# A change to a kernel

A Trainium2 kernel in Tile for eight cores. Each change is traced through the code before it is run; then its result is given, and at the end why.

## The inputs

From the reference program:

~~~python
D_MODEL = 1024
BATCH = 1
SEQ = 256
DEPTH = 2
MEM_LEN = 256
EPS = 1e-6
MIX_WIDTH = D_MODEL
GROUP_WIDTH = MIX_WIDTH // 4
GLA_HEADS = 4
GLA_DV = GROUP_WIDTH // GLA_HEADS
GLA_DK = GLA_DV // 2
GLA_RANK = 16
GLA_TAU = 16.0
GLA_CHUNK = 64
POOL_WINDOWS = (2, 4, 8, 16)
POOL_GROUPS = len(POOL_WINDOWS)
POOL_CG = GROUP_WIDTH // POOL_GROUPS
DSA_HEADS = 4
DSA_DH = GROUP_WIDTH // DSA_HEADS
IDX_HEADS = 8
IDX_DIM = 32
DSA_TOPK_MAX = 256
DSA_QBLOCK = 128
SGU_GROUPS = 4
SGU_CHUNK = 128
SGU_CG = GROUP_WIDTH // SGU_GROUPS
REL_BUCKETS = 32
REL_MAX_DIST = 128
XA_HEADS = 4
XA_DH = 64
D_FF = 2816
N_EXPERTS = 8
TOP_K = 2
D_FF_EXPERT = 3584
IN_SPLITS = (
    GLA_HEADS * GLA_DK, GLA_HEADS * GLA_DK, GROUP_WIDTH, GROUP_WIDTH, GLA_RANK,
    GROUP_WIDTH,
    GROUP_WIDTH, GROUP_WIDTH, GROUP_WIDTH, IDX_HEADS * IDX_DIM, IDX_DIM, IDX_HEADS,
    2 * GROUP_WIDTH,
)
IN_WIDTH = sum(IN_SPLITS)
kernel_name = 'hybrid_parallel_group_block'
F32 = jnp.float32
~~~

## The kernel

This version passes the check below. Parts that the changes do not touch are left out, as marked.

~~~python
import math
import numpy as np
import ml_dtypes
import concourse.bass as bass
from concourse import mybir
from concourse.kernels.custom_comms.mesh import (
    tile_mesh_allgather_device,
    tile_mesh_alltoall_device,
    tile_mesh_reducescatter_device,
)
G8 = [list(range(8))]
BF = mybir.dt.bfloat16
F16 = mybir.dt.float16
F32 = mybir.dt.float32
AF = mybir.ActivationFunctionType
OP = mybir.AluOpType
# ... lines 17 to 57 left out
def _pool_band():
    out = np.zeros((8, 128, 2, 128), np.float32)
    for pid in range(8):
        hf, g = pid // 4, pid % 4
        win = (2, 4, 8, 16)[g]
        for i in range(128):
            t = hf * 128 + i
            cnt = min(t + 1, win)
            for s in range(max(0, t - win + 1), t + 1):
# ... lines 67 to 69 left out
def kernel(tc, ins, outs):
# ... lines 71 to 74 left out
    anti = np.fliplr(ident).copy()
# ... lines 76 to 80 left out
    c_bf = nc.inline_tensor(cb.astype(bfn), name="c_bf")
# ... lines 82 to 84 left out
    c_f = nc.inline_tensor(np.concatenate([ident, smask, iota1], axis=1), name="c_f")
# ... lines 86 to 96 left out
    def mkpool(**kw):
        p = tc.tile_pool(**kw)
        pools.append(p)
        return p.__enter__()
    cp = mkpool(name="cp", bufs=1)
    wp = mkpool(name="wp", bufs=1)
    ap = mkpool(name="ap", bufs=1)
    pp = mkpool(name="pp", bufs=8, space=bass.MemoryType.PSUM)
    def ps(name="ps", dt=F32, cols=512, parts=128):
        return pp.tile([128, 512 if dt == F32 else 1024], dt, name=name, tag="b")
# ... lines 107 to 178 stand in the diff
    band = cp.tile([128, 2, 128], BF, name="band")
    nc.sync.dma_start(out=band[:], in_=c_band[bass.ds(pid_s, 1), :, :].rearrange("o p (a t) -> p (o a) t", a=2))
    oh = cp.tile([33, 512], BF, name="oh")
    nc.scalar.dma_start(out=oh[:], in_=c_oh[:, :])
    rb = cp.tile([33, 1], BF, name="rb")
    nc.vector.memset(rb[:], 1.0)
    nc.scalar.dma_start(out=rb[0:32, :], in_=ins["rel_bias"][:, :])
    wa2 = cp.tile([128, 2, 32], BF, name="wa2")
    nc.scalar.dma_start(out=wa2[32:48, :, :], in_=ins["gla_wa2"].rearrange("l r c -> r l c"))
    prm = cp.tile([128, 16], BF, name="prm")
    nc.vector.memset(prm[:], 0.0)
    colw = dict(ba=0, gnorm=2, pb=4, pscale=6)
    nc.scalar.dma_start(out=prm[0:32, 0:2], in_=ins["gla_ba"].rearrange("l c -> c l"))
    nc.scalar.dma_start(out=prm[0:64, 2:4], in_=ins["gla_norm"].rearrange("l c -> c l"))
    nc.scalar.dma_start(out=prm[64:128, 4:6], in_=ins["pool_b"].rearrange("l o c -> c (l o)"))
    nc.scalar.dma_start(out=prm[64:128, 6:8], in_=ins["pool_scale"].rearrange("l c -> c l"))
    prf = cp.tile([128, 16], F32, name="prf")
    nc.vector.tensor_copy(prf[:], prm[:])
    plw = cp.tile([64, 2, 64], BF, name="plw")
    nc.scalar.dma_start(out=plw[:], in_=ins["pool_w"].rearrange("l o c d -> c (l o) d"))
    lng = cp.tile([128, 2, 64], BF, name="lng")
    lnb = cp.tile([128, 2, 64], BF, name="lnb")
    nc.scalar.dma_start(out=lng[:], in_=ins["sgu_ln_g"].rearrange("l c -> (l c)").partition_broadcast(128).rearrange("p (l c) -> p l c", l=2))
    nc.scalar.dma_start(out=lnb[:], in_=ins["sgu_ln_b"].rearrange("l c -> (l c)").partition_broadcast(128).rearrange("p (l c) -> p l c", l=2))
    sgw = cp.tile([128, 2, 128], BF, name="sgw")
    nc.scalar.dma_start(out=sgw[:], in_=ins["sgu_w"].rearrange("l o t s -> t (l o) s"))
    sgb = cp.tile([1, 2, 128], BF, name="sgb")
    nc.scalar.dma_start(out=sgb[:], in_=ins["sgu_b"].rearrange("l o t -> o l t"))
    wkv = cp.tile([128, 2, 8, 64], BF, name="wkv")
    nc.scalar.dma_start(out=wkv[:], in_=ins["xa_wkv"].rearrange("l (k p) c -> p l k c", p=128))
    rtb = cp.tile([128, 8, 8], BF, name="rtb")
# ... lines 210 to 261 stand in the diff
        for l in range(2):
            nc.gpsimd.tensor_tensor(out=wg[:, l], in0=wkv[:, l], in1=bc(gains["norm_mem"][:, l, :].unsqueeze(2), [128, 8, 64]), op=OP.mult)
        for l in range(2):
            p = ps("kvk")
            for k in range(8):
                nc.tensor.matmul(p[0:64, 0:256], wg[:, l, k, :], mn_all[:, :, k, :], start=k == 0, stop=k == 7)
            nc.scalar.copy(kv_k[:, l, :], p[0:64, 0:256])
# ... lines 269 to 272 left out
            nc.scalar.copy(kv_v[:, l].rearrange("p a c -> p (a c)"), p[:, 0:128])
        kA = cp.tile([64, 8, 512], F16, name="kA")
        vA = cp.tile([128, 8, 256], F16, name="vA")
        tile_mesh_allgather_device(tc, kA[:], kv_k[:].rearrange("p l m -> p (l m)"), "R p f -> S p R f", replica_groups=G8)
        tile_mesh_allgather_device(tc, vA[:], kv_v[:].rearrange("p l a c -> p (l a c)"), "R p f -> S p R f", replica_groups=G8)
        return kA, vA
    Tb = cp.tile([128, 256], BF, name="Tb")
    def bias_prep():
        p = ps("bias")
        nc.tensor.matmul(p[0:1, 0:512], rb[0:33, :], oh[0:33, :], start=True, stop=True)
        bv = cp.tile([1, 512], BF, name="bv")
        nc.scalar.copy(bv[:], p[0:1, 0:512])
        nc.sync.dma_start(out=bias_dram[:].unsqueeze(0), in_=bv[:])
        nc.sync.dma_start(out=Tb[:, 0:128], in_=bass.AP(bias_dram, 128, [[1, 128], [1, 128]]))
        nc.sync.dma_start(out=Tb[:, 128:256], in_=bass.AP(bias_dram, (1 - hf_s) * 256, [[1, 128], [1, 128]]))
    sgT = cp.tile([128, 2, 128], BF, name="sgT")
    def sgu_prep():
        for l in range(2):
            p = ps("sgt", BF)
            nc.tensor.transpose(p[:, 0:128], sgw[:, l, :], I_b)
            nc.vector.tensor_tensor(out=sgT[:, l, :], in0=p[:, 0:128], in1=TRIU, op=OP.mult)
    m1 = ins["moe_w1"][0, 0].rearrange("(k p) f -> p k f", p=128)
    m3 = ins["moe_w3"][0, 0].rearrange("(k p) f -> p k f", p=128)
# ... lines 296 to 304 stand in the diff
            t = wp.tile([128, 8, 256], BF, name=f"mp{len(wtiles)}", tag=f"mp{len(wtiles)}")
            pace(nc.sync.dma_start(out=t[:], in_=src[:, :, 256 * i : 256 * i + 256]), after)
            wtiles.append(t[:])
    def prefetch_area(tag, n, after=None):
        big = wp.tile([128, n, 8, 256], BF, name="ma_" + tag, tag=tag)
        for j in range(n):
            src, i = pieces[len(wtiles)]
            pace(nc.sync.dma_start(out=big[:, j], in_=src[:, :, 256 * i : 256 * i + 256]), after)
            wtiles.append(big[:, j])
# ... lines 314 to 320 stand in the diff
            for k in range(8):
                if full:
                    nc.tensor.matmul(p[0:n, 0:256], win[:, k, c0 : c0 + n], hno[:, :, k, :], start=k == 0, stop=k == 7)
                else:
                    nc.tensor.matmul(p[0:n, 0:128], win[:, k, c0 : c0 + n], hh(k), start=k == 0, stop=k == 7)
            return p
        kiT = ap.tile([128, 256], F16, name="kiT")
        p = wst(128, 128, True)
        nc.scalar.copy(kiT[:], p[:, 0:256])
        qiT = ap.tile([128, 2, 128], F16, name="qiT")
        for j in range(2):
            p = wst(512 + 128 * j, 128, False)
# ... lines 333 to 341 stand in the diff
        dts = []
        for i in range(4):
            p = ps("dots")
            for j in range(2):
                nc.tensor.matmul(p[:, 256 * j : 256 * j + 256], qiT[32 * i : 32 * i + 32, j, :], kiT[32 * i : 32 * i + 32, :], start=True, stop=True)
# ... lines 347 to 353 stand in the diff
        z3 = ap.tile([128, 128], F16, name="z3")
        p = wst(256, 128, False)
        nc.scalar.copy(z3[:], p[:, 0:128])
        zt = ap.tile([128, 2, 192], F16, name="zt")
# ... lines 358 to 372 stand in the diff
        st = ap.tile([128, 6], F32, name="st")
        nc.vector.bn_stats(out=st[:], in_=gv[:])
        mv = ap.tile([128, 2], F32, name="mv")
        nc.vector.bn_aggr(out=mv[:], in_=st[:])
        rs = ap.tile([128, 1], F32, name="rs")
        act(rs[:], mv[:, 1:2], AF.Ln, bias=epsc[:])
        act(rs[:], rs[:], AF.Exp, scale=-0.5)
        vn = ap.tile([128, 64], F32, name="vn")
        nc.vector.tensor_scalar(out=vn[:], in0=gv[:, bass.ds(g_v * 64, 64)], scalar1=mv[:, 0:1], scalar2=rs[:], op0=OP.subtract, op1=OP.mult)
        nc.gpsimd.tensor_tensor(out=vn[:], in0=vn[:], in1=lng[:, l, :], op=OP.mult)
        vnb = ap.tile([128, 64], F16, name="vnb")
        nc.gpsimd.tensor_tensor(out=vnb[:], in0=vn[:], in1=lnb[:, l, :], op=OP.add)
        oo = ap.tile([128, 2, 4, 2, 32], F16, name="oo")
        def dst(rows, m, c=0):
            return oo[rows, c, :, m, :]
        def as4(a):
            return a.rearrange("p (s t) -> p s t", s=4)
# ... lines 390 to 392 left out
        pTs = ap.tile([64, 128], F16, name="pTs")
        nc.scalar.copy(pTs[:], pw[0:64, 0:128])
        py = ps("pooly")
        nc.tensor.matmul(py[64:128, 0:128], plw[:, l, :], pTs[:], start=True, stop=True)
        nc.vector.tensor_scalar(out=dst(slice(64, 128), 0), in0=as4(py[64:128, 0:128]), scalar1=prf[64:128, 4 + l : 5 + l], scalar2=prf[64:128, 6 + l : 7 + l], op0=OP.add, op1=OP.mult)
        pm = ps("sgum")
        nc.tensor.matmul(pm[64:128, 0:128], vnb[:], sgT[:, l, :], start=True, stop=False)
        nc.tensor.matmul(pm[64:128, 0:128], ONE[0:1, 0:64], sgb[:, l, :], start=False, stop=True)
        nc.vector.tensor_tensor(out=dst(slice(64, 128), 1), in0=as4(pm[64:128, 0:128]), in1=as4(gu[64:128, :]), op=OP.mult)
# ... lines 402 to 404 left out
        act(ab[:], pl[0:32, 0:256], AF.Abs, bias=prf[0:32, l : l + 1])
        act(ab[:], ab[:], AF.Exp, scale=-1.0)
        act(ab[:], ab[:], AF.Ln, bias=ONEc[0:32, :])
        la = ap.tile([32, 256], F32, name="la", tag="la")
        nc.vector.tensor_scalar(out=la[:], in0=pl[0:32, 0:256], scalar1=prf[0:32, l : l + 1], scalar2=0.0, op0=OP.add, op1=OP.min)
        nc.vector.tensor_tensor(out=la[:], in0=la[:], in1=ab[:], op=OP.subtract)
        cs = ap.tile([32, 256], F32, name="cs", tag="cs")
        nc.vector.tensor_tensor_scan(out=cs[:], data0=SMASK[0:32, :], data1=la[:], initial=0.0, op0=OP.mult, op1=OP.add)
        eb = ap.tile([32, 256], F32, name="eb")
        act(eb[:], cs[:], AF.Exp, scale=1.0 / 16)
        enb = ap.tile([32, 256], F32, name="enb")
        act(enb[:], cs[:], AF.Exp, scale=-1.0 / 16)
        qt = ap.tile([32, 128], BF, name="qt")
        nc.vector.scalar_tensor_tensor(out=qt[:], in0=z3[0:32, :], scalar=32.0 ** -0.5, in1=eb[:, 0:128], op0=OP.mult, op1=OP.mult)
        kt = ap.tile([32, 256], F32, name="kt")
        nc.vector.tensor_tensor(out=kt[:], in0=z1[0:32, :], in1=enb[:], op=OP.mult)
# ... lines 421 to 429 left out
        nc.scalar.copy(kdt[:].rearrange("p a c -> p (a c)"), pkd[:, 0:64])
# ... lines 431 to 436 left out
        nc.scalar.copy(s1[:], pkvA[0:32, 0:64])
        nc.vector.scalar_tensor_tensor(out=s1[:], in0=s1[:], scalar=eb[:, 255:256], in1=pkvB[0:32, 0:64], op0=OP.mult, op1=OP.add)
        sa = ap.tile([32, 64], F16, name="sa")
        nc.vector.tensor_scalar(out=sa[:], in0=s1[:], scalar1=HF[0:32, :], scalar2=1.0, op0=OP.mult, op1=OP.mult)
        sb = ap.tile([32, 64], F16, name="sb")
        nc.vector.scalar_tensor_tensor(out=sb[:], in0=sa[:], scalar=eb[:, 63:64], in1=pkvA[0:32, 64:128], op0=OP.mult, op1=OP.add)
        pat = ps("att")
        nc.tensor.matmul(pat[:, 0:128], kth[:], qt[:], start=True, stop=True)
        att = ap.tile([128, 128], F16, name="att")
        nc.vector.tensor_tensor(out=att[:], in0=pat[:, 0:128], in1=BLK, op=OP.mult)
# ... lines 447 to 450 left out
        osq = ap.tile([64, 128], F16, name="osq")
        act(osq[:], po[0:64, 0:128], AF.Square)
        pms = ps("glams")
        nc.tensor.matmul(pms[0:64, 0:128], ONE[0:64, 0:64], osq[:], start=True, stop=True)
        orr = ap.tile([64, 128], F32, name="orr")
        act(orr[:], pms[0:64, 0:128], AF.Ln, bias=epsc[0:64, :], scale=1.0 / 64)
        act(orr[:], orr[:], AF.Exp, scale=-0.5)
        nc.vector.tensor_tensor(out=orr[:], in0=orr[:], in1=gs[:], op=OP.mult)
        nc.vector.tensor_tensor(out=dst(slice(0, 64), 0), in0=as4(po[0:64, 0:128]), in1=as4(orr[:]), op=OP.mult)
        m8 = ap.tile([128, 8], F32, name="m8")
        cur = sc
        for r in range(8):
            nc.vector.max(out=m8[:], in_=cur[:])
            nc.vector.match_replace(out=scw[:], in_to_replace=m8[:], in_values=cur[:], imm_value=-3e30)
            cur = scw
        pen = ap.tile([128, 256], F32, name="pen", tag="cs")
        nc.vector.tensor_scalar(out=pen[:], in0=scw[:], scalar1=-2e30, scalar2=-240000.0, op0=OP.is_gt, op1=OP.mult)
# ... lines 468 to 471 left out
        nc.vector.tensor_tensor(out=lm[:], in0=plg[:, 0:256], in1=pen[:], op=OP.add)
        prob = softmax(lm[:])
        pT = ps("pT", F16)
        for a in range(2):
            nc.tensor.transpose(pT[:, 128 * a : 128 * a + 128], prob[:, 128 * a : 128 * a + 128], I_h[:])
        pTs2 = ap.tile([128, 2, 128], F16, name="pTs2")
        nc.vector.tensor_copy(pTs2[:].rearrange("p a c -> p (a c)"), pT[:, 0:256])
# ... lines 479 to 486 stand in the diff
        nc.vector.tensor_reduce(out=mx[:], in_=lg, axis=AX.X, op=OP.max)
        nc.vector.tensor_scalar(out=mx[:], in0=mx[:], scalar1=-0.125, scalar2=1.0, op0=OP.mult, op1=OP.mult)
        e = ap.tile([128, 256], F32, name="sm_e", tag="ab")
        sm = ap.tile([128, 1], F32, name="sm_s", bufs=2)
        act(e[:], lg, AF.Exp, bias=mx[:], scale=0.125, accum_out=sm[:])
        nc.vector.reciprocal(out=sm[:], in_=sm[:])
        prob = ap.tile([128, 256], F16, name="sm_p", bufs=1)
        nc.vector.tensor_scalar(out=prob[:], in0=e[:], scalar1=sm[:], scalar2=1.0, op0=OP.mult, op1=OP.mult)
        return prob
    def out_proj(oo, wout):
# ... lines 497 to 503 stand in the diff
            for g in range(4):
                for m in range(2):
                    nc.tensor.matmul(p[:, 32 * c : 32 * c + 32], wout[:, g, m, 128 * c : 128 * c + 128], osel[:, g, m, :], start=n == 0, stop=n == 7)
                    n += 1
        return nc.vector.tensor_tensor(out=hT[:].rearrange("p k t -> p (k t)"), in0=hT[:].rearrange("p k t -> p (k t)"), in1=p[:, 0:256], op=OP.add)
    def cross(l, xw, kA, vA):
        wq, wo = xw
        hq = rms(hT, gains["norm_xa"][:, l, :], "hn_xa")
        p = ps("xq")
        for h in range(4):
            for k in range(8):
                nc.tensor.matmul(p[0:64, 32 * h : 32 * h + 32], wq[:, k, 64 * h : 64 * h + 64], hq[:, k, :], start=k == 0, stop=k == 7)
        qs = ap.tile([64, 128], F16, name="xqs")
        nc.scalar.copy(qs[:], p[0:64, 0:128])
        plg = ps("xlg")
        for h in range(4):
            nc.tensor.matmul(plg[32 * h : 32 * h + 32, 0:256], qs[:, 32 * h : 32 * h + 32], kA[:, h, 256 * l : 256 * l + 256], start=True, stop=True, tile_position=(0, 32 * h))
        prob = softmax(plg[:, 0:256])
        pT = ps("xpT", F16)
        for a in range(2):
            nc.tensor.transpose(pT[:, 128 * a : 128 * a + 128], prob[:, 128 * a : 128 * a + 128], I_h[:])
        pTs = ap.tile([128, 2, 128], F16, name="xpTs")
        nc.vector.tensor_copy(pTs[:].rearrange("p a c -> p (a c)"), pT[:, 0:256])
        po = ps("xo")
        for h in range(4):
            r = slice(64 * (h % 2), 64 * (h % 2) + 64)
            c = slice(32 * (h // 2), 32 * (h // 2) + 32)
            for a in range(2):
                v = vA[:, 4 + h, 128 * l + 64 * a : 128 * l + 64 * a + 64]
                nc.tensor.matmul(po[r, c], v, pTs[:, a, 32 * h : 32 * h + 32], start=a == 0, stop=a == 1)
        os_ = ap.tile([128, 2, 32], F16, name="xos")
        nc.scalar.copy(os_[:].rearrange("p a t -> p (a t)"), po[:, 0:64])
        p = ps("xwo")
        for c in range(8):
            for a in range(2):
# ... lines 539 to 547 stand in the diff
        if eng == 0:
# ... lines 549 to 575 stand in the diff
            for j in range(2):
                c = 2 * c2 + j
                for a, n in ((0, 128), (1, 128), (2, 96)):
                    nc.tensor.matmul(p[:, 256 * j : 256 * j + 256], f2[0:n, a, 128 * c : 128 * c + 128], acts[0:n, a, :], start=a == 0, stop=a == 2)
            evac_part(part, p, c2, c2 % 2)
        return part
    bias_prep()
# ... lines 583 to 617 stand in the diff
    lgt = ap.tile([32, 8], F32, name="lgt")
    nc.vector.tensor_copy(lgt[:], pr[0:32, 0:8])
    rm8 = ap.tile([32, 8], F32, name="rm8")
    nc.vector.max(out=rm8[:], in_=lgt[:])
    nm1 = ap.tile([32, 1], F32, name="nm1")
    nc.vector.tensor_scalar(out=nm1[:], in0=rm8[:, 0:1], scalar1=-1.0, scalar2=1.0, op0=OP.mult, op1=OP.mult)
    re = ap.tile([32, 8], F32, name="re")
    act(re[:], lgt[:], AF.Exp, bias=nm1[:])
    rsel = ap.tile([32, 8], F32, name="rsel")
    rsm = ap.tile([32, 1], F32, name="rsm")
    nc.vector.scalar_tensor_tensor(out=rsel[:], in0=lgt[:], scalar=rm8[:, 1:2], in1=re[:], op0=OP.is_ge, op1=OP.mult, accum_out=rsm[:])
# ... lines 629 to 647 stand in the diff
    nc.vector.tensor_copy(mskb[:], msk[:])
    psl = ps("slot")
    nc.tensor.matmul(psl[:, 0:2], STRI, mskb[:], start=True, stop=False)
    nc.tensor.matmul(psl[:, 1:2], ONE, mskb[:, 0:1], start=False, stop=True)
    slot = ap.tile([128, 2], F32, name="slot")
    nc.vector.scalar_tensor_tensor(out=slot[:], in0=psl[:, 0:2], scalar=1.0, in1=msk[:], op0=OP.add, op1=OP.mult)
    def moe_pass(base, part, first_pass):
        sel = ap.tile([128, 2, CAP], BF, name="sel")
        selg = ap.tile([128, 2, CAP], BF, name="selg")
        for a in range(2):
            nc.vector.tensor_scalar(out=sel[:, a, :], in0=IOTA1[:, base : base + CAP], scalar1=slot[:, a : a + 1], scalar2=1.0, op0=OP.is_equal, op1=OP.mult)
            nc.vector.tensor_scalar(out=selg[:, a, :], in0=IOTA1[:, base : base + CAP], scalar1=slot[:, a : a + 1], scalar2=gate[:, a : a + 1], op0=OP.is_equal, op1=OP.mult)
        xg = ap.tile([128, 8, CAP], BF, name="xg", tag="t2c")
        for h in range(2):
            p = ps("xg")
            for k in range(4):
                for a in range(2):
                    nc.tensor.matmul(p[:, CAP * k : CAP * k + CAP], hntok[:, a, 128 * (4 * h + k) : 128 * (4 * h + k) + 128], sel[:, a, :], start=a == 0, stop=a == 1)
            d = xg[:, 4 * h : 4 * h + 4, :].rearrange("p k c -> p (k c)")
            if h == 0:
                nc.scalar.copy(d, p[:, 0:512])
            else:
                nc.vector.tensor_copy(d, p[:, 0:512])
        pg = ps("pg", BF)
        for a in range(2):
# ... lines 673 to 678 stand in the diff
            for j in range(2):
                w = wtiles[2 * (f // 2) + j]
                for k in range(8):
                    nc.tensor.matmul(p[:, CAP * j : CAP * j + CAP], w[:, k, 128 * (f % 2) : 128 * (f % 2) + 128], xg[:, k, :], start=k == 0, stop=k == 7)
            s = ap.tile([128, CAP], F32, name="msilu", bufs=3)
            act(s[:], p[:, 0:CAP], AF.Silu)
            nc.vector.tensor_tensor(out=ac[:, f, :], in0=s[:], in1=p[:, CAP : 2 * CAP], op=OP.mult)
        ys = ap.tile([128, 1024], BF, name="ys", tag="t2b")
        p0, p1 = ps("y0"), ps("y1")
        for f in range(28):
            for j, p in ((0, p0), (1, p1)):
                nc.tensor.matmul(p[:, 0:512], ac[:, f, :], w2[f][:, 512 * j : 512 * j + 512], start=f == 0, stop=f == 27)
        nc.scalar.copy(ys[:, 0:512], p0[:, 0:512])
        nc.vector.tensor_copy(ys[:, 512:1024], p1[:, 0:512])
        for c2 in range(4):
            p = ps("my")
            for j in range(2):
                c = 2 * c2 + j
                nc.tensor.matmul(p[:, 256 * j : 256 * j + 256], ys[:, 128 * c : 128 * c + 128], pgs[:], start=True, stop=True)
# ... lines 698 to 714 stand in the diff
    for p in reversed(pools):
        p.__exit__(None, None, None)
~~~

## The check

Each version is built for the chip and then run in the instruction-level simulator with its race detector on. The run must end, and the outputs must be finite and agree with the reference within bounds. A version can fail by a data race, a semaphore race, a deadlock, NaN or inf, wrong values, a read of memory that it has not written, or a refusal by the build. The simulator fills memory that was never written with NaN and refuses most reads of bytes that still belong to an earlier tile. Tile gives a tile its slot at its first write; tiles of one tag take their slots in the order in which the code first writes them, while other ready work may be reordered; a deadlock over slots is found when the kernel is built.

## Change 1, to the kernel above

~~~diff
--- before.py
+++ after.py
@@ -107,72 +107,146 @@
     pid_s = nc.sync.partition_id()
     g_s = nc.sync.snap(pid_s % 4)
     hf_s = nc.sync.snap(pid_s // 4)
-    hf_v = nc.vector.snap(nc.vector.partition_id() // 4)
-    pid_p = nc.gpsimd.partition_id()
-    hf_p = nc.gpsimd.snap(pid_p // 4)
-    g_v = nc.vector.snap(nc.vector.partition_id() % 4)
+    pid_v = nc.vector.partition_id()
+    hf_v = nc.vector.snap(pid_v // 4)
+    hf_a = nc.scalar.snap(nc.scalar.partition_id() // 4)
+    g_v = nc.vector.snap(pid_v % 4)
     xt = ap.tile([32, 1024], BF, name="xt", tag="t2a")
     nc.sync.dma_start(out=xt[:], in_=ins["x"][0])
-    mt = ap.tile([32, 1024], BF, name="mt", tag="t2b")
-    nc.scalar.dma_start(out=mt[:], in_=ins["mem"][0])
     cbt = cp.tile([128, 768], BF, name="cbt")
-    nc.scalar.dma_start(out=cbt[:], in_=c_bf[:, :])
+    nc.scalar.dma_start(out=cbt[:, 0:128], in_=c_bf[:, 0:128])
+    grow = cp.tile([72, 128], BF, name="grow")
+    for i, nm in enumerate(("norm_mix", "norm_xa", "norm_ffn", "norm_mem")):
+        nc.scalar.dma_start(out=grow[16 * i : 16 * i + 16, :], in_=ins[nm].rearrange("l (k p) -> (l k) p", p=128))
+    nc.scalar.dma_start(out=grow[64:72, :], in_=ins["final_norm"].rearrange("(k p) -> k p", p=128))
     I_b, J_b, BLK, TRIU, STRI, ONE = (cbt[:, i * 128 : (i + 1) * 128] for i in range(6))
-    I_h = cp.tile([128, 128], F16, name="I_h")
-    nc.vector.tensor_copy(I_h[:], I_b)
-    cft = cp.tile([128, 640], F32, name="cft")
-    nc.scalar.dma_start(out=cft[:], in_=c_f[:, :])
-    I_f, SMASK, IOTA1 = cft[:, 0:128], cft[:, 128:384], cft[:, 384:640]
-    gains = {}
-    for nm in ("norm_mix", "norm_xa", "norm_ffn", "norm_mem"):
-        t = cp.tile([128, 2, 8], BF, name="g_" + nm)
-        nc.scalar.dma_start(out=t[:], in_=ins[nm].rearrange("l (k p) -> p l k", p=128))
-        gains[nm] = t
-    t = cp.tile([128, 8], BF, name="g_final")
-    nc.scalar.dma_start(out=t[:], in_=ins["final_norm"].rearrange("(k p) -> p k", p=128))
-    g_final = t
     epsc = cp.tile([128, 1], F32, name="epsc")
     nc.vector.memset(epsc[:], EPS)
     ONEc = cp.tile([128, 1], F32, name="onec")
     nc.vector.memset(ONEc[:], 1.0)
+    ones_h = cp.tile([128, 128], F16, name="ones_h")
+    nc.vector.memset(ones_h[:], 1.0)
+    gT = cp.tile([128, 72], BF, name="gT")
+    gains = {nm: gT[:, 16 * i : 16 * i + 16].rearrange("p (l k) -> p l k", l=2) for i, nm in enumerate(("norm_mix", "norm_xa", "norm_ffn", "norm_mem"))}
+    g_final = gT[:, 64:72]
+    def bc(a, shape):
+        return a.to_broadcast(shape)
+    def pace(d, after):
+        for i in after if isinstance(after, (list, tuple)) else (after,):
+            if i is not None:
+                tc.add_manual_dep(d.ins, i.ins.name, mybir.DependencyInfo(mybir.DependencyClass.Sync, mybir.DependencyReason.DATA), reason="pace")
     OFF = dict(aq=0, ak=128, av=256, ag=512, lr=768, bu=784, cq=1040, ck=1296, cv=1552, qi=1808, ki=2064, wi=2096, du=2104, dv=2360)
-    WIN = 1224
-    def load_win(l):
+    WIN = 1256
+    def load_win(l, first=None, rest=None):
         w = wp.tile([128, 8, WIN], BF, name=f"win{l}", tag="win")
         src = ins["w_in"][l]
-        def ld(c0, start, n):
-            nc.sync.dma_start(out=w[:, :, c0 : c0 + n], in_=src[:, start if isinstance(start, int) else bass.ds(start, n)][:, 0:n].rearrange("(k p) c -> p k c", p=128) if not isinstance(start, int) else src[:, start : start + n].rearrange("(k p) c -> p k c", p=128))
-        for j in range(4):
-            ld(128 + 32 * j, OFF["ki"], 32)
-        ld(512, OFF["qi"], 256)
-        ld(64, g_s * 64 + OFF["ck"], 64)
-        ld(0, g_s * 32 + OFF["ak"], 32)
-        ld(32, OFF["lr"], 32)
-        ld(256, g_s * 32 + OFF["aq"], 64)
-        ld(320, g_s * 64 + OFF["cq"], 64)
-        ld(384, g_s * 64 + OFF["ag"], 64)
-        ld(448, g_s * 64 + OFF["du"], 64)
-        ld(768, g_s * 64 + OFF["av"], 64)
-        ld(832, g_s * 64 + OFF["cv"], 64)
-        ld(896, g_s * 64 + OFF["bu"], 64)
-        ld(960, OFF["dv"], 256)
-        ld(1216, OFF["wi"], 8)
+        def ld(c0, start, n, after=None):
+            v = src[:, start : start + n] if isinstance(start, int) else src[:, bass.ds(start, n)]
+            i = nc.sync.dma_start(out=w[:, :, c0 : c0 + n], in_=v.rearrange("(k p) c -> p k c", p=128))
+            if after is not None:
+                pace(i, after)
+        ld(512, OFF["qi"], 296, first)
+        ld(808, OFF["dv"], 256, first)
+        nc.vector.tensor_copy(w[:, :, 128:256].rearrange("p k (j c) -> p k j c", j=4), bc(w[:, :, 768:800].unsqueeze(2), [128, 8, 4, 32]))
+        r = rest() if callable(rest) else rest
+        ld(64, g_s * 64 + OFF["ck"], 64, r)
+        ld(0, g_s * 32 + OFF["ak"], 32, r)
+        ld(32, OFF["lr"], 32, r)
+        ld(256, g_s * 32 + OFF["aq"], 64, r)
+        ld(320, g_s * 64 + OFF["cq"], 64, r)
+        ld(1064, g_s * 64 + OFF["av"], 64, r)
+        ld(1128, g_s * 64 + OFF["cv"], 64, r)
+        ld(1192, g_s * 64 + OFF["bu"], 64, r)
+        ld(384, g_s * 64 + OFF["ag"], 64, r)
+        ld(448, g_s * 64 + OFF["du"], 64, r)
         return w
-    def load_wout(l):
+    def load_wout(l, after=None):
         w = wp.tile([128, 4, 2, 1024], BF, name=f"wout{l}", tag="wout")
         src = ins["w_out"][l].rearrange("(m h g p) c -> h m p g c", m=2, h=2, g=4, p=64)
         for m in range(2):
             for h in range(2):
-                nc.sync.dma_start(out=w[64 * h : 64 * h + 64, :, m, :], in_=src[h, m])
+                pace(nc.sync.dma_start(out=w[64 * h : 64 * h + 64, :, m, :], in_=src[h, m]), after)
         return w
-    def load_xw(l):
+    def load_xw(l, after=None):
         w = wp.tile([128, 4096], BF, name=f"xw{l}", tag="xw")
         wq = w[:, 0:2048].rearrange("p (k c) -> p k c", k=8)
         wo = w[:, 2048:4096].rearrange("p (k c) -> p k c", k=2)
-        nc.sync.dma_start(out=wq, in_=ins["xa_wq"][l].rearrange("(k p) c -> p k c", p=128))
-        nc.sync.dma_start(out=wo, in_=ins["xa_wo"][l].rearrange("(k p) c -> p k c", p=128))
+        pace(nc.sync.dma_start(out=wq, in_=ins["xa_wq"][l].rearrange("(k p) c -> p k c", p=128)), after)
+        pace(nc.sync.dma_start(out=wo, in_=ins["xa_wo"][l].rearrange("(k p) c -> p k c", p=128)), after)
         return wq, wo
-    win0 = load_win(0)
+    hT = cp.tile([128, 8, 32], F32, name="hT")
+    seg = {"load": None, "ops": []}
+    TABLE = (AF.Exp, AF.Ln, AF.Gelu_apprx_tanh, AF.Tanh, AF.Silu)
+    def nosync(frm, to):
+        tc.add_manual_dep(frm.ins, to.ins.name, mybir.DependencyInfo(mybir.DependencyClass.NoSync, mybir.DependencyReason.DATA), reason="order")
+    def act_set(name):
+        i = nc.scalar.preload_act_table_set(name)
+        for o in seg["ops"]:
+            nosync(i, o)
+        seg["ops"] = []
+        seg["load"] = i
+    def act(out, in_, f, bias=None, scale=None, **kw):
+        i = act_raw(out, in_, f, bias, scale, **kw)
+        if f in TABLE:
+            nosync(i, seg["load"])
+            seg["ops"].append(i)
+        return i
+    def act_raw(out, in_, f, bias=None, scale=None, **kw):
+        a = dict(kw)
+        if bias is not None:
+            a["bias"] = bias
+        if scale is not None:
+            a["scale"] = scale
+        return nc.scalar.activation(out, in_, f, **a)
+    done = {}
+    def rms(src, gain, name, out_dt=F16):
+        sq = ap.tile([128, 8, 32], F16, name="rms_sq", bufs=2)
+        act(sq[:], src[:], AF.Square)
+        p = ps("rms_ps")
+        for k in range(8):
+            nc.tensor.matmul(p[:, 0:32], ones_h[:], sq[:, k, :], start=k == 0, stop=k == 7)
+        hg = src
+        if gain is not None:
+            hg = ap.tile([128, 8, 32], F32, name="rms_hg", tag="rms_hg", bufs=2)
+            nc.vector.tensor_tensor(out=hg[:], in0=src[:], in1=bc(gain.unsqueeze(2), [128, 8, 32]), op=OP.mult)
+        ln = ap.tile([128, 32], F32, name="rms_ln", bufs=2)
+        act(ln[:], p[:, 0:32], AF.Ln, bias=epsc[:], scale=1.0 / 1024)
+        act(ln[:], ln[:], AF.Exp, scale=-0.5)
+        o = ap.tile([128, 8, 32], out_dt, name=name, bufs=1)
+        done["rms"] = nc.vector.tensor_tensor(out=o[:], in0=hg[:], in1=bc(ln[:].unsqueeze(1), [128, 8, 32]), op=OP.mult)
+        return o
+    def warm(src, n):
+        p = ps("warm")
+        v = src[:].rearrange("p k t -> p (k t)")
+        for _ in range(n):
+            nc.tensor.matmul(p[:, 0:256], ones_h[:], v, start=True, stop=True)
+    def tin(src, dst):
+        p = ps("tin", BF)
+        for k in range(8):
+            nc.tensor.transpose(p[:, 32 * k : 32 * k + 32], src[:, 128 * k : 128 * k + 128], I_b[0:32, 0:32])
+        nc.vector.tensor_copy(dst[:].rearrange("p k t -> p (k t)"), p[:, 0:256])
+    def gather_hn(hn, name):
+        o = ap.tile([128, 8, 8, 32], F16, name="hn_all", tag="hn_all", bufs=1)
+        tile_mesh_allgather_device(tc, o[:].rearrange("p r k t -> p r (k t)"), hn[:].rearrange("p k t -> p (k t)"), "R p f -> S p R f", replica_groups=G8)
+        return o
+    act_set("natural_log_exp_and_others")
+    tin(xt, hT)
+    pgt = ps("gT", BF)
+    nc.tensor.transpose(pgt[:, 0:72], grow[:], I_b[0:72, 0:72])
+    nc.vector.tensor_copy(gT[:], pgt[:, 0:72])
+    hn = rms(hT, gains["norm_mix"][:, 0, :], "hn_mix")
+    rms0 = done["rms"]
+    win0 = load_win(0, None, rms0)
+    hn_all = gather_hn(hn, "mix0")
+    warm(hn, 10)
+    nc.scalar.dma_start(out=cbt[:, 128:768], in_=c_bf[:, 128:768])
+    cft = cp.tile([128, 640], F32, name="cft")
+    nc.scalar.dma_start(out=cft[:], in_=c_f[:, :])
+    I_f, SMASK, IOTA1 = cft[:, 0:128], cft[:, 128:384], cft[:, 384:640]
+    I_h = cp.tile([128, 128], F16, name="I_h")
+    nc.vector.tensor_copy(I_h[:], I_b)
+    mt = ap.tile([32, 1024], BF, name="mt", tag="t2b")
+    nc.scalar.dma_start(out=mt[:], in_=ins["mem"][0])
     hft = cp.tile([128, 258], F32, name="hft")
     nc.sync.dma_start(out=hft[:], in_=c_hf[bass.ds(hf_s, 1), :, :].rearrange("o p c -> p (o c)"))
     CAUS, HF, NHF = hft[:, 0:256], hft[:, 256:257], hft[:, 257:258]
@@ -210,52 +284,14 @@
     nc.scalar.dma_start(out=rtb[:], in_=ins["router"][0].rearrange("(k p) e -> p k e", p=128))
     rtf = cp.tile([128, 8, 8], F32, name="rtf")
     nc.vector.tensor_copy(rtf[:], rtb[:])
-    def bc(a, shape):
-        return a.to_broadcast(shape)
-    hT = cp.tile([128, 8, 32], F32, name="hT")
-    def act(out, in_, f, bias=None, scale=None, **kw):
-        a = dict(kw)
-        if bias is not None:
-            a["bias"] = bias
-        if scale is not None:
-            a["scale"] = scale
-        return nc.scalar.activation(out, in_, f, **a)
-    def rms(src, gain, name, out_dt=F16):
-        sq = ap.tile([128, 8, 32], F16, name="rms_sq", bufs=2)
-        act(sq[:], src[:], AF.Square)
-        p = ps("rms_ps")
-        for k in range(8):
-            nc.tensor.matmul(p[:, 0:32], ONE, sq[:, k, :], start=k == 0, stop=k == 7)
-        hg = src
-        if gain is not None:
-            hg = ap.tile([128, 8, 32], F32, name="rms_hg", tag="rms_hg", bufs=2)
-            nc.vector.tensor_tensor(out=hg[:], in0=src[:], in1=bc(gain.unsqueeze(2), [128, 8, 32]), op=OP.mult)
-        ln = ap.tile([128, 32], F32, name="rms_ln", bufs=2)
-        act(ln[:], p[:, 0:32], AF.Ln, bias=epsc[:], scale=1.0 / 1024)
-        act(ln[:], ln[:], AF.Exp, scale=-0.5)
-        o = ap.tile([128, 8, 32], out_dt, name=name, bufs=1)
-        nc.vector.tensor_tensor(out=o[:], in0=hg[:], in1=bc(ln[:].unsqueeze(1), [128, 8, 32]), op=OP.mult)
-        return o
-    def tin(src, dst):
-        p = ps("tin", BF)
-        for k in range(8):
-            nc.tensor.transpose(p[:, 32 * k : 32 * k + 32], src[:, 128 * k : 128 * k + 128], I_b[0:32, 0:32])
-        nc.vector.tensor_copy(dst[:].rearrange("p k t -> p (k t)"), p[:, 0:256])
-    def gather_hn(hn, name):
-        o = ap.tile([128, 8, 8, 32], F16, name="hn_all", tag="hn_all", bufs=1)
-        tile_mesh_allgather_device(tc, o[:].rearrange("p r k t -> p r (k t)"), hn[:].rearrange("p k t -> p (k t)"), "R p f -> S p R f", replica_groups=G8)
-        return o
-    tin(xt, hT)
-    hn = rms(hT, gains["norm_mix"][:, 0, :], "hn_mix")
-    hn_all = gather_hn(hn, "mix0")
-    mT = cp.tile([128, 8, 32], F32, name="mT")
-    tin(mt, mT)
-    mn = rms(mT, None, "mn")
-    mn_all = ap.tile([128, 8, 8, 32], F16, name="mn_all", tag="part")
-    tile_mesh_allgather_device(tc, mn_all[:].rearrange("p r k t -> p r (k t)"), mn[:].rearrange("p k t -> p (k t)"), "R p f -> S p R f", replica_groups=G8)
     kv_k = cp.tile([64, 2, 256], F16, name="kv_k")
     kv_v = cp.tile([128, 2, 2, 64], F16, name="kv_v")
     def kv_compute():
+        mT = ap.tile([128, 8, 32], F32, name="mT")
+        tin(mt, mT)
+        mn = rms(mT, None, "mn")
+        mn_all = ap.tile([128, 8, 8, 32], F16, name="mn_all", tag="part")
+        tile_mesh_allgather_device(tc, mn_all[:].rearrange("p r k t -> p r (k t)"), mn[:].rearrange("p k t -> p (k t)"), "R p f -> S p R f", replica_groups=G8)
         wg = cp.tile([128, 2, 8, 64], F16, name="wkvg")
         mnc = ap.tile([128, 8, 256], F16, name="mnc", tag="hn_all")
         nc.gpsimd.tensor_copy(mnc[:].rearrange("p k (r t) -> p k r t", r=8), mn_all[:].rearrange("p r k t -> p k r t"))
@@ -296,9 +332,6 @@
     m2 = ins["moe_w2"][0, 0].rearrange("(f p) c -> p f c", p=128)
     pieces = [(src, i) for i in range(14) for src in (m1, m3)]
     wtiles = []
-    def pace(d, after):
-        if after is not None:
-            tc.add_manual_dep(d.ins, after.ins.name, mybir.DependencyInfo(mybir.DependencyClass.Sync, mybir.DependencyReason.DATA), reason="pace")
     def prefetch(n, after=None):
         for _ in range(n):
             src, i = pieces[len(wtiles)]
@@ -314,7 +347,7 @@
     def mixers(l, hn_all, win):
         hno = ap.tile([128, 2, 8, 128], F16, name="hno")
         first = nc.vector.tensor_copy(hno[:, 0].rearrange("p k (r t) -> p k r t", r=4), hn_all[:, bass.ds(hf_v * 4, 4), :, :].rearrange("p r k t -> p k r t"))
-        nc.vector.tensor_copy(hno[:, 1].rearrange("p k (r t) -> p k r t", r=4), hn_all[:, bass.ds(4 - hf_v * 4, 4), :, :].rearrange("p r k t -> p k r t"))
+        nc.scalar.copy(hno[:, 1].rearrange("p k (r t) -> p k r t", r=4), hn_all[:, bass.ds(4 - hf_a * 4, 4), :, :].rearrange("p r k t -> p k r t"))
         hh = lambda k: hno[:, 0, k, :]
         def wst(c0, n, full):
             p = ps("z")
@@ -333,9 +366,9 @@
             nc.vector.tensor_copy(qiT[:, j, :], p[:, 0:128])
         pn2 = ps("n2")
         for k in range(8):
-            nc.tensor.matmul(pn2[:, 0:264], hh(k), win[:, k, 960:1224], start=k == 0, stop=k == 7)
+            nc.tensor.matmul(pn2[:, 0:264], hh(k), win[:, k, 800:1064], start=k == 0, stop=k == 7)
         wi = ap.tile([128, 8], F32, name="wi")
-        nc.vector.tensor_copy(wi[:], pn2[:, 256:264])
+        nc.vector.tensor_copy(wi[:], pn2[:, 0:8])
         sc = ap.tile([128, 256], F32, name="sc")
         scw = ap.tile([128, 256], F32, name="scw")
         rl = ap.tile([128, 4, 512], F32, name="rl", tag="ac")
@@ -347,7 +380,13 @@
             act(rl[:, i, :], p[:, 0:512], AF.Relu)
         for h in range(8):
             i, j = h % 4, h // 4
-            nc.vector.scalar_tensor_tensor(out=sc[:], in0=rl[:, i, 256 * j : 256 * j + 256], scalar=wi[:, h : h + 1], in1=CAUS if h == 0 else sc[:], op0=OP.mult, op1=OP.add)
+            r = rl[:, i, 256 * j : 256 * j + 256]
+            if h == 1:
+                nc.vector.tensor_scalar(out=scw[:], in0=r, scalar1=wi[:, h : h + 1], scalar2=1.0, op0=OP.mult, op1=OP.mult)
+            else:
+                acc = sc if h % 2 == 0 else scw
+                nc.vector.scalar_tensor_tensor(out=acc[:], in0=r, scalar=wi[:, h : h + 1], in1=CAUS if h == 0 else acc[:], op0=OP.mult, op1=OP.add)
+        nc.vector.tensor_tensor(out=sc[:], in0=sc[:], in1=scw[:], op=OP.add)
         z1 = ap.tile([128, 256], F16, name="z1")
         p = wst(0, 128, True)
         nc.scalar.copy(z1[:], p[:, 0:256])
@@ -358,15 +397,17 @@
         for a in range(2):
             p = ps("n1")
             for k in range(8):
-                nc.tensor.matmul(p[:, 0:192], hno[:, a, k, :], win[:, k, 768:960], start=k == 0, stop=k == 7)
+                nc.tensor.matmul(p[:, 0:192], hno[:, a, k, :], win[:, k, 1064:1256], start=k == 0, stop=k == 7)
             nc.scalar.copy(zt[:, a, :], p[:, 0:192])
         p4 = wst(384, 128, False)
         gv = ap.tile([128, 256], F32, name="gv")
-        act(gv[:], pn2[:, 0:256], AF.Gelu_apprx_tanh)
+        act_set("gelu_apprx_tanh_and_others")
+        act(gv[:], pn2[:, 8:264], AF.Gelu_apprx_tanh)
         gu = ap.tile([128, 128], F32, name="gu")
         act(gu[64:128, :], p4[64:128, 0:128], AF.Gelu_apprx_tanh)
         tg = ap.tile([64, 128], F32, name="tg")
         act(tg[:], p4[0:64, 0:128], AF.Tanh, scale=0.5)
+        act_set("natural_log_exp_and_others")
         gs = ap.tile([64, 128], F32, name="gs")
         nc.vector.scalar_tensor_tensor(out=gs[:], in0=tg[:], scalar=1.0, in1=p4[0:64, 0:128], op0=OP.add, op1=OP.mult)
         nc.vector.tensor_scalar(out=gs[:], in0=gs[:], scalar1=prf[0:64, 2 + l : 3 + l], scalar2=0.5, op0=OP.mult, op1=OP.mult)
@@ -479,8 +520,10 @@
         pc = ps("dsao")
         for a in range(2):
             nc.tensor.matmul(pc[0:64, 0:128], zt[:, a, 64:128], pTs2[:, a, :], start=a == 0, stop=a == 1)
-        nc.vector.tensor_copy(dst(slice(0, 64), 1), as4(pc[0:64, 0:128]))
-        nc.gpsimd.tensor_copy(oo[:, 1], oo[:, 0])
+        nc.gpsimd.tensor_copy(oo[64:128, 1], oo[64:128, 0])
+        nc.gpsimd.tensor_copy(dst(slice(0, 64), 0, 1), dst(slice(0, 64), 0, 0))
+        nc.vector.tensor_copy(dst(slice(0, 64), 1, 0), as4(pc[0:64, 0:128]))
+        nc.scalar.copy(dst(slice(0, 64), 1, 1), as4(pc[0:64, 0:128]))
         return oo, first
     def softmax(lg):
         mx = ap.tile([128, 1], F32, name="sm_mx", bufs=2)
@@ -497,7 +540,7 @@
         rec = ap.tile([128, 8, 2, 32], F16, name="orec")
         tile_mesh_alltoall_device(tc, rec[:].rearrange("p r m t -> p r (m t)"), oo[:].rearrange("p c s m t -> p (c s) (m t)"), replica_groups=G8)
         osel = ap.tile([128, 4, 2, 32], F16, name="osel")
-        nc.vector.tensor_copy(osel[:], rec[:, bass.ds(hf_v * 4, 4), :, :])
+        done["osel"] = nc.vector.tensor_copy(osel[:], rec[:, bass.ds(hf_v * 4, 4), :, :])
         p = ps("wo")
         for c in range(8):
             n = 0
@@ -539,9 +582,12 @@
                 nc.tensor.matmul(p[:, 32 * c : 32 * c + 32], wo[:, a, 128 * c : 128 * c + 128], os_[:, a, :], start=a == 0, stop=a == 1)
         return nc.vector.tensor_tensor(out=hT[:].rearrange("p k t -> p (k t)"), in0=hT[:].rearrange("p k t -> p (k t)"), in1=p[:, 0:256], op=OP.add)
     def reduce_add(part):
-        rsum = ap.tile([128, 256], BF, name="rsum")
-        tile_mesh_reducescatter_device(tc, rsum[:], part[:].rearrange("p s k t -> p s (k t)"), "R p S f -> S p f", replica_groups=G8)
-        nc.vector.tensor_tensor(out=hT[:].rearrange("p k t -> p (k t)"), in0=hT[:].rearrange("p k t -> p (k t)"), in1=rsum[:], op=OP.add)
+        rec = ap.tile([128, 8, 256], BF, name="prec", tag="hn_all")
+        tile_mesh_alltoall_device(tc, rec[:], part[:].rearrange("p s k t -> p s (k t)"), replica_groups=G8)
+        p = ps("rsum")
+        for r in range(8):
+            nc.tensor.matmul(p[:, 0:256], I_b, rec[:, r, :], start=r == 0, stop=r == 7)
+        return nc.vector.tensor_tensor(out=hT[:].rearrange("p k t -> p (k t)"), in0=hT[:].rearrange("p k t -> p (k t)"), in1=p[:, 0:256], op=OP.add)
     def evac_part(part, p, c2, eng):
         src = p[:, 0:512].rearrange("p (c s t) -> p c s t", c=2, s=8)
         d = part[:, :, 2 * c2 : 2 * c2 + 2, :].rearrange("p s c t -> p c s t")
@@ -549,27 +595,30 @@
             nc.scalar.copy(d, src)
         else:
             nc.vector.tensor_copy(d, src)
-    def load_ffn():
+    def load_ffn(after=None):
         w = wp.tile([128, 8704], BF, name="ffn", tag="ffn")
         f1 = w[:, 0:2816].rearrange("p (k f) -> p k f", k=8)
         f3 = w[:, 2816:5632].rearrange("p (k f) -> p k f", k=8)
         f2 = w[:, 5632:8704].rearrange("p (a c) -> p a c", a=3)
-        nc.sync.dma_start(out=f1, in_=ins["ffn_w1"][0].rearrange("(k p) f -> p k f", p=128))
-        nc.sync.dma_start(out=f3, in_=ins["ffn_w3"][0].rearrange("(k p) f -> p k f", p=128))
-        nc.sync.dma_start(out=f2[:, 0:2, :], in_=ins["ffn_w2"][0, 0:256, :].rearrange("(a p) c -> p a c", p=128))
-        nc.sync.dma_start(out=f2[0:96, 2, :], in_=ins["ffn_w2"][0, 256:352, :])
+        pace(nc.sync.dma_start(out=f1, in_=ins["ffn_w1"][0].rearrange("(k p) f -> p k f", p=128)), after)
+        pace(nc.sync.dma_start(out=f3, in_=ins["ffn_w3"][0].rearrange("(k p) f -> p k f", p=128)), after)
+        pace(nc.sync.dma_start(out=f2[:, 0:2, :], in_=ins["ffn_w2"][0, 0:256, :].rearrange("(a p) c -> p a c", p=128)), after)
+        pace(nc.sync.dma_start(out=f2[0:96, 2, :], in_=ins["ffn_w2"][0, 256:352, :]), after)
         return f1, f3, f2
     def dense_ffn(hn_all, fw):
         f1, f3, f2 = fw
+        act_set("silu_and_others")
         acts = ap.tile([128, 3, 256], BF, name="facts")
         for a, n in ((0, 128), (1, 128), (2, 96)):
             p = ps("fh")
             for j, w in ((0, f1), (1, f3)):
                 for k in range(8):
-                    nc.tensor.matmul(p[0:n, 256 * j : 256 * j + 256], w[:, k, 128 * a : 128 * a + n], hn_all[:, :, k, :], start=k == 0, stop=k == 7)
+                    done["ffn"] = nc.tensor.matmul(p[0:n, 256 * j : 256 * j + 256], w[:, k, 128 * a : 128 * a + n], hn_all[:, :, k, :], start=k == 0, stop=k == 7)
+                    done.setdefault("ffn0", done["ffn"])
             s = ap.tile([128, 256], F32, name="fsilu", tag="rms_hg", bufs=2)
             act(s[0:n, :], p[0:n, 0:256], AF.Silu)
             nc.vector.tensor_tensor(out=acts[0:n, a, :], in0=s[0:n, :], in1=p[0:n, 256:512], op=OP.mult)
+        act_set("natural_log_exp_and_others")
         part = ap.tile([128, 8, 8, 32], BF, name="part", tag="part")
         for c2 in range(4):
             p = ps("fy")
@@ -583,35 +632,38 @@
     sgu_prep()
     oo, first = mixers(0, hn_all, win0)
     kA, vA = kv_compute()
-    wout0 = load_wout(0)
-    xw0 = load_xw(0)
-    fw = load_ffn()
-    win1 = load_win(1)
+    wout0 = load_wout(0, first)
+    xw0 = load_xw(0, first)
+    fw = load_ffn(first)
     out_proj(oo, wout0)
-    wout1 = load_wout(1)
-    i = cross(0, xw0, kA, vA)
-    xw1 = load_xw(1)
-    prefetch(4, i)
+    win1 = load_win(1, done["osel"], done["osel"])
+    cross(0, xw0, kA, vA)
     hn = rms(hT, gains["norm_ffn"][:, 0, :], "hn_ffn")
     hn_all = gather_hn(hn, "ffn0")
+    warm(hn, 10)
     part = dense_ffn(hn_all, fw)
+    wout1 = load_wout(1, done["ffn0"])
     reduce_add(part)
     hn = rms(hT, gains["norm_mix"][:, 1, :], "hn_mix")
     hn_all = gather_hn(hn, "mix1")
+    warm(hn, 10)
     oo, first = mixers(1, hn_all, win1)
-    prefetch(10, first)
-    prefetch_area("ffn", 4, first)
-    prefetch_area("win", 4, first)
+    xw1 = load_xw(1, first)
+    prefetch(11, first)
     out_proj(oo, wout1)
-    i = cross(1, xw1, kA, vA)
-    prefetch_area("wout", 4, i)
-    prefetch_area("xw", 2, i)
-    w2 = []
-    for j in range(14):
-        t = wp.tile([128, 2, 1024], BF, name=f"w2_{j}", tag=f"mp{j}")
-        nc.sync.dma_start(out=t[:], in_=m2[:, 2 * j : 2 * j + 2, :])
-        w2 += [t[:, 0, :], t[:, 1, :]]
+    prefetch(3, done["osel"])
+    prefetch_area("ffn", 3, done["osel"])
+    cross(1, xw1, kA, vA)
+    act_set("natural_log_exp_and_others")
     hnf = rms(hT, gains["norm_ffn"][:, 1, :], "hn_moe", F32)
+    hnh = ap.tile([128, 8, 32], F16, name="hnh")
+    nc.scalar.copy(hnh[:], hnf[:])
+    hnt = ap.tile([32, 1040], F16, name="hnt", tag="t2a")
+    p = ps("hnt", F16)
+    for k in range(8):
+        nc.tensor.transpose(p[0:32, 128 * k : 128 * k + 128], hnh[:, k, :], I_h[:])
+    nc.scalar.copy(hnt[:, 0:512], p[0:32, 0:512])
+    nc.vector.tensor_copy(hnt[:, 512:1024], p[0:32, 512:1024])
     pr = ps("rt")
     for k in range(8):
         nc.tensor.matmul(pr[0:32, 0:8], hnf[:, k, :], rtf[:, k, :], start=k == 0, stop=k == 7)
@@ -629,19 +681,21 @@
     nc.vector.reciprocal(out=rsm[:], in_=rsm[:])
     gsend = ap.tile([32, 8], F32, name="gsend")
     nc.vector.tensor_scalar(out=gsend[:], in0=rsel[:], scalar1=rsm[:], scalar2=1.0, op0=OP.mult, op1=OP.mult)
+    nc.vector.tensor_copy(hnt[:, 1024:1040], gsend[:].bitcast(F16))
+    hntok = ap.tile([128, 2, 1040], F16, name="hntok", tag="hn_all")
+    tile_mesh_allgather_device(tc, hntok[:], hnt[:], "R (a p) f -> S (R p) a f", replica_groups=G8, sizes={"a": 2, "p": 16})
     gate = ap.tile([128, 2], F32, name="gate")
-    tile_mesh_alltoall_device(tc, gate[:], gsend[:], "R (a p) S -> S (R p) a", replica_groups=G8, sizes={"a": 2, "p": 16})
-    hnt = ap.tile([32, 1024], BF, name="hnt", tag="t2a")
-    for h in range(2):
-        p = ps("hnt")
-        for k in range(4):
-            nc.tensor.transpose(p[0:32, 128 * k : 128 * k + 128], hnf[:, 4 * h + k, :], I_f)
-        if h == 0:
-            nc.scalar.copy(hnt[:, 0:512], p[0:32, 0:512])
-        else:
-            nc.vector.tensor_copy(hnt[:, 512:1024], p[0:32, 0:512])
-    hntok = ap.tile([128, 2, 1024], BF, name="hntok", tag="hn_all")
-    tile_mesh_allgather_device(tc, hntok[:], hnt[:], "R (a p) f -> S (R p) a f", replica_groups=G8, sizes={"a": 2, "p": 16})
+    gall = hntok[:, :, 1024:1040].bitcast(F32)
+    got = nc.vector.tensor_copy(gate[:].unsqueeze(2), gall[:, :, bass.ds(pid_v, 1)])
+    prefetch_area("win", 4, got)
+    prefetch_area("wout", 4, got)
+    prefetch_area("xw", 2, got)
+    prefetch_area("ffx", 1, got)
+    w2 = []
+    for j in range(14):
+        t = wp.tile([128, 2, 1024], BF, name=f"w2_{j}", tag=f"mp{j}")
+        nc.sync.dma_start(out=t[:], in_=m2[:, 2 * j : 2 * j + 2, :])
+        w2 += [t[:, 0, :], t[:, 1, :]]
     msk = ap.tile([128, 2], F32, name="msk")
     nc.vector.tensor_scalar(out=msk[:], in0=gate[:], scalar1=0.0, scalar2=1.0, op0=OP.is_gt, op1=OP.mult)
     mskb = ap.tile([128, 2], BF, name="mskb")
@@ -673,6 +727,7 @@
             nc.tensor.transpose(pg[:, 128 * a : 128 * a + 128], selg[:, a, :], I_b)
         pgs = ap.tile([128, 256], BF, name="pgs")
         nc.scalar.copy(pgs[:].rearrange("c (r a q) -> c a r q", r=8, a=2), pg[:, 0:256].rearrange("c (a r q) -> c a r q", a=2, r=8))
+        act_set("silu_and_others")
         ac = ap.tile([128, 28, CAP], BF, name="ac", tag="ac")
         for f in range(28):
             p = ps("mh")
@@ -698,17 +753,15 @@
             evac_part(part, p, c2, c2 % 2)
     part = ap.tile([128, 8, 8, 32], BF, name="part", tag="part")
     moe_pass(0, part, True)
+    act_set("natural_log_exp_and_others")
     reduce_add(part)
-    hf_ = rms(hT, g_final[:, :], "hn_fin", F32)
+    hf_ = rms(hT, g_final[:, :], "hn_fin", BF)
     ot = ap.tile([32, 1024], BF, name="ot", tag="t2a")
-    for h in range(2):
-        p = ps("ot")
-        for k in range(4):
-            nc.tensor.transpose(p[0:32, 128 * k : 128 * k + 128], hf_[:, 4 * h + k, :], I_f)
-        if h == 0:
-            nc.scalar.copy(ot[:, 0:512], p[0:32, 0:512])
-        else:
-            nc.vector.tensor_copy(ot[:, 512:1024], p[0:32, 0:512])
+    p = ps("ot", BF)
+    for k in range(8):
+        nc.tensor.transpose(p[0:32, 128 * k : 128 * k + 128], hf_[:, k, :], I_b)
+    nc.scalar.copy(ot[:, 0:512], p[0:32, 0:512])
+    nc.vector.tensor_copy(ot[:, 512:1024], p[0:32, 512:1024])
     oall = wp.tile([32, 8, 1024], BF, name="oall", tag="wout")
     tile_mesh_allgather_device(tc, oall[:], ot[:], "R p f -> S p R f", replica_groups=G8)
     nc.sync.dma_start(out=outs[0][0].rearrange("(r t) d -> t r d", r=8), in_=oall[:])
~~~

### Trace

1. Hunks, in order.
- Preamble: `grow`, `gT`, `ones_h` replace five gain tiles. `WIN` goes 1224→1256 with a new column map. `act_set`, `pace`, `nosync`, `warm` are new. `I_h`, `cft` and `mt` load later.
- `mT` goes from `cp` to `ap`; its gather moves into `kv_compute`.
- `mixers`: `hno[:, 1]` copied on ScalarE with `hf_a`; `pn2` columns 800:1064; even and odd score accumulators; zt columns 1064:1256; split `oo` copies.
- `reduce_add`: all-to-all into `prec` (tag `hn_all`) and eight identity matmuls.
- Main flow: paced loads, tag `ffx`, `hnt` widened to 1040 F16 with the gates, `hntok` 4160 bytes per partition.
- Tail: BF `hn_fin` and one-bank transposes.

2. Does the column map agree with its readers? `ld(512, OFF["qi"], 296, first)` takes 1808..2104: qi lands at 512..768, ki at 768..800, wi at 800..808. dv lands at 808..1064. Then av 1064..1128, cv 1128..1192, bu 1192..1256. `win[:, k, 800:1064]` therefore gives wi in `pn2[:, 0:8]` and dv in 8:264, as the new lines read. Columns 128:256 are four copies of ki, written by the VectorE copy before `wst(128, 128, True)`. Trips j=0 and j=3 write 128..160 and 224..256. The map is consistent.

3. Gains: `grow` rows 0..63 come from four `[16, 128]` views and 64..71 from the final norm, so all 72 rows are written. The transpose uses `I_b[0:72, 0:72]`, loaded by the first `cbt` DMA. `gT[:, 16*i : 16*i+16]` split as l, k matches the row order. Nothing unwritten is read.

4. Scores: h=0 writes `sc` from `CAUS`; h=1 writes `scw` with `tensor_scalar`, so the first odd accumulation at h=3 reads written data. h=7 ends on `scw`, then `sc = sc + scw`. Later `match_replace` rewrites `scw`, ordered after by tile dependencies. Sound.

5. `oo`: gpsimd copies rows 64:128 of both m, and rows 0:64 of m=0. VectorE and ScalarE write m=1 for c=0 and c=1 from `pc`. Every element of `oo[:, 1]` is written. Both engines read one PSUM bank, and the Trainium skill's PSUM page says simultaneous reads of a bank and quadrant collide; `pc` is one Tile tile, and Tile serializes same-bank pairs of two engines within a tensor. That closes it.

6. `reduce_add`: `rec` is 8·256·2 = 4096 bytes in `hn_all`, whose previous holder was read by `dense_ffn` or `moe_pass` before. Matmuls r=0 (start), r=3, r=7 (stop) accumulate fp32 in one bank. `warm` writes one bank eight tiles deep in the rotation and is never read; nothing depends on its value.

7. Could pacing make a cycle? `load_win(1, done["osel"], done["osel"])` waits for a copy already traced, and its slot waits for layer 0's reads. `wout1` waits on `ffn0` and on `out_proj`'s reads. The `got`-paced areas precede the w2 loads on the sync queue; the latter need early wtiles released by `moe_pass`, whose late wtiles (14 to 27) are queued ahead. Pieces: 11+3+3+4+4+2+1 = 28, matching 14·2. No cycle is seen.

8. Activation tables: each `act_set` gets a NoSync edge to earlier table functions, and each later one gets an edge to the load. Exp and Ln share one set. Whether Tanh is in the gelu set is not stated by the Trainium skill, so nothing is concluded from it.

9. Gates: `nc.vector.tensor_copy(hnt[:, 1024:1040], gsend[:].bitcast(F16))` moves fp32 halves as F16 values. The upper half of a gate in (0, 1) is a finite F16. The lower half is nearly random, so about 1 in 32 of 512 nonzero gates shows an all-ones F16 exponent, an inf or NaN pattern in passing. Read back as fp32, the relative error is at most about 2^-14. The matmuls read only `hntok` columns 0..1023. Values stay right; a finiteness test on that copy would be a risk.

10. Space. New costs in `wp` are `ffx` (8·256·2 = 4096 bytes) and `win` (+512). `wp`: win 20096, wout 16384, xw 8192, ffn 17408, fourteen mp tags of 4096 = 57344, ffx 4096. Sum 123520.

11. `cp`, padded to 32 bytes: cbt 1536, grow 256, epsc and onec 64, ones_h 256, gT 160, hT 1024, cft 2560, I_h 256, hft 1056 → 7168. band 512, oh 1024, rb 32, wa2 128, prm 32, prf 64, plw 256, lng and lnb 512, sgw 512, sgb 512 → 10752. wkv 2048, rtb 128, rtf 256, kv_k 1024, kv_v 512, wkvg 2048, kA 8192, vA 4096, Tb 512, bv 1024, sgT 512 → 31104.

12. `ap`, printed tiles only: t2a 2080, t2b 2048, t2c 2048, rms_sq 1024, rms_hg 2048, rms_ln 256, six norm outputs 3584, hn_all 4160, mT 1024, part 4096, hno 4096 → 26464. kiT and qiT 1024, wi 32, sc and scw 2048, ac 8192, z1, z3 and zt 1536, gv, gu, tg and gs 2560, st, mv and rs 96, vn and vnb 384, oo 1024, pTs 256 → 43616. ab, la, cs, eb, enb 5120, qt 256, kt 1024, s1, sa and sb 512, att 256, osq 256, orr 512, m8 32, pTs2 512, softmax 640 → 52736. orec and osel 1536, cross 896, facts 1536, hnh 512, eleven small router tiles 352, sel, selg and pgs 1536, msilu 1536 → 60640.

13. Sum: 123520 + 31104 + 60640 = 215264 bytes, without left-out tiles such as `kth`, `kdt`. The Trainium skill's SBUF page gives 224 KiB less 16 KiB of descriptor scratch, about 208 KiB, or about 212,800 bytes. The excess is about 2,400. Counted alike, the version before is 118912 + 31616 + 60032 = 210560, which fits with about 2,300 to spare. Dropping the padding saves only some hundreds of bytes. Distinct tags in these open pools do not share, so nothing printed reclaims the 4096 of `ffx`.

14. Forecast: the logic traced here holds, its riskiest access being the gates as F16 halves. The fault met first should be space: the build finds the pools over the partition's usable bytes, on every schedule. The doubt is whether the builder's limit is exactly 208 KiB.

Verdict before the run: the build refuses it (chance of passing: 40 in 100).

### Result

The version was refused by the build.

~~~text
ValueError: Not enough space for pool "ap" with 60.09375 kb per partition, max_allocated=0 in MemoryType.SB. There was 56.84375 kb per partition left
Pool allocated at kernel.py:100
~~~

## Trying a fix

Step 13 found this fault. Pool "ap" asks for 60.09375 kb where 56.84375 kb is left, so 3.25 kb, 3328 bytes, must go. Tag "ffx" costs 4096 for one piece; "ffn", sized 17408, holds four pieces in 16384 but is given only three.

~~~diff
--- before.py
+++ after.py
@@ -653,5 +653,5 @@
     out_proj(oo, wout1)
     prefetch(3, done["osel"])
-    prefetch_area("ffn", 3, done["osel"])
+    prefetch_area("ffn", 4, done["osel"])
     cross(1, xw1, kA, vA)
     act_set("natural_log_exp_and_others")
@@ -691,5 +691,4 @@
     prefetch_area("wout", 4, got)
     prefetch_area("xw", 2, got)
-    prefetch_area("ffx", 1, got)
     w2 = []
     for j in range(14):
~~~

Without "ffx" 60.84375 kb is left for "ap", which needs 60.09375: 768 bytes spare. The pieces still sum to 11+3+4+4+4+2 = 28, in order, and dense_ffn has read "ffn" before the area is refilled. The fourth piece only loads earlier. Faults hidden by the refusal may now show, above all the gates moved as F16 halves, some with NaN patterns, and the new rotation of "hn_all". These keep the chance below certainty. Chance of passing: 77 in 100.

The patched version produced NaN or inf.

~~~text
concourse.bass_interp.WorkerFailure: Worker process crashed during simulation: 1 (exit code 1), 2 (exit code 1), 3 (exit code 1), 4 (exit code 1), 5 (exit code 1), 6 (exit code 1), 7 (exit code 1), 8 (exit code 1)
Worker 1 raised bass_rust.NonfiniteError: gsend_1550 has 5 nan elements, 0.9765625%
(The other workers' errors are in this exception's `raised`, and on stderr.)
~~~

### A second try, on top of the first

The first fault is gone: every pool was placed and the run reached the router. The second one was hidden behind it, and step 9 had named its risk. Worker 1 reports 5 nan elements in gsend, 0.9765625%. gsend holds 32·8 = 256 F32, but the new line reads gsend[:].bitcast(F16), 32·16 = 512 halves, and 5/512 is that share. A low half-word with an all-ones F16 exponent is NaN though its gate is finite. The repair must never read the gates' raw fp32 bits as F16. The copy should write F32 into the view of hnt. The allgather likely reads the same halves, so both its sides become F32 too: a finite F16 has high byte at most 0x7B or 0xFB, so no pair of them makes an F32 NaN or inf.

~~~diff
--- before.py
+++ after.py
@@ -682,7 +682,7 @@
     gsend = ap.tile([32, 8], F32, name="gsend")
     nc.vector.tensor_scalar(out=gsend[:], in0=rsel[:], scalar1=rsm[:], scalar2=1.0, op0=OP.mult, op1=OP.mult)
-    nc.vector.tensor_copy(hnt[:, 1024:1040], gsend[:].bitcast(F16))
+    nc.vector.tensor_copy(hnt[:, 1024:1040].bitcast(F32), gsend[:])
     hntok = ap.tile([128, 2, 1040], F16, name="hntok", tag="hn_all")
-    tile_mesh_allgather_device(tc, hntok[:], hnt[:], "R (a p) f -> S (R p) a f", replica_groups=G8, sizes={"a": 2, "p": 16})
+    tile_mesh_allgather_device(tc, hntok[:].bitcast(F32), hnt[:].bitcast(F32), "R (a p) f -> S (R p) a f", replica_groups=G8, sizes={"a": 2, "p": 16})
     gate = ap.tile([128, 2], F32, name="gate")
     gall = hntok[:, :, 1024:1040].bitcast(F32)
~~~

Gates stay F32 from gsend through hnt and hntok to gate; the matmuls read only F16 columns 0 to 1023. Offset 2048 and the row of 2080 bytes are multiples of 4, so 520 F32 elements fit, and no space is added. New risks are a bitcast of whole tiles refused by the gather, and a fault in the MoE pass or the last all-to-all, which no run has reached. Both look moderate. Chance of passing: 80 in 100.

The patched version passed the check.

The pass confirms that the pools fit and that the gates cross as F32; it was not run on a chip. It cures both faults and gives up the `ffx` slot, with later pieces moved one place. The F32 gather was not tested apart from the F32 copy. "A low half-word with an all-ones F16 exponent is NaN" is false where its mantissa is zero: that is inf.

## Why change 1 failed

Without `offset=`, tags in open pools add up, and together they must fit the partition. The build's message sets the size of pool `ap` against what was left, and the SBUF page gives the partition's size. Before the change, `prefetch_area("ffn", 4, first)` used room that `load_ffn` had already sized.

A compute copy must not read raw fp32 bits through a float view in which their halves can spell NaN or inf, because the simulator tests the elements as viewed. A view of their own dtype avoids this. Before the change, `gsend` went as F32 straight into `gate`.

On a chip. The build refuses this version, so no program exists and nothing reaches a chip.

The trace in hindsight. The forecast was right about space, and steps 10 to 13 decided it. Step 1 is wrong in two places: `ones_h` replaces `ONE` in `rms`, not a gain tile, and `pace` is not new, since the change only moves it and lets it take a list. Nothing later rests on either. Step 13's "nothing printed reclaims the 4096 of `ffx`" is false: the printed `ffn` slot has room for a fourth piece, and the first try used it. Step 13's excess covers printed tiles only. The message's shortfall is about 900 bytes larger: 896 inside `ap` (61536 against 60640), which tiles like the named `kth` and `kdt` would likely supply. Step 12's 256 bytes for `s1` rest on a left-out `tile()` call. Its sizes with `CAP` rest on a left-out value, though `p[:, 0:512]` filled by four blocks implies 128.

The result settles step 14's doubt: the 56.84375 kb left and the 154624 bytes of `cp` and `wp` make 212832, so the builder's limit is about 208 KiB, not exactly that. The first try's run settles the risk in step 9: the finiteness test does apply to the copy. Step 9's rate means about 2 of the 64 nonzero gates of a core, inf included, and one core showed 5 NaN. Its "Values stay right" was not tested, since the run stopped at that copy, and the patched version no longer needs it. Step 14's "the logic traced here holds" is therefore too strong for a check that demands finite operands.

To carry over. When a change gives a prefetch area a new tag in a pool that stays open, add its bytes to all open pools against the usable partition size, and check whether an existing tag's slot already has room for the piece. When it packs fp32 values into a narrower tile, view the tile as fp32 for the copy, not the values as F16.
